# A change to a kernel

A Trainium2 kernel in raw Bass. Each change is traced through the code before it is run; then its result is given, and at the end why.

## The inputs

From the reference program:

~~~python
D_MODEL = 1024
BATCH = 1
SEQ = 256
DEPTH = 2
N_A_LAYERS = DEPTH // 2
N_B_LAYERS = DEPTH - N_A_LAYERS
PLE_DIM = 256
SSM_DIM = D_MODEL
SSM_GROUP_DIM = 16
SSM_GROUPS = SSM_DIM // SSM_GROUP_DIM
SSM_STATE = 64
SSM_CHUNK = 128
N_HEADS = 8
HEAD_DIM = 64
Q_BLOCK = 128
REL_BUCKETS = 32
REL_MAX_EXACT = REL_BUCKETS // 2
REL_MAX_DIST = 128
D_FF = 2816
CONV_WIDTH = 3
NEG_INF = -1e30
EPS = 1e-6
A_HEADS = 8
A_KV_HEADS = 2
A_WIDTH = A_HEADS * HEAD_DIM
A_KV_WIDTH = A_KV_HEADS * HEAD_DIM
IDX_HEADS = 4
IDX_DIM = 64
IDX_SCALE = (IDX_HEADS * IDX_DIM) ** -0.5
TOPK_MAX = 256
POOL_WINDOWS = (2, 4, 8, 16)
POOL_GROUP = 128
POOL_WIDTH = POOL_GROUP * len(POOL_WINDOWS)
EVEN_MIX_WIDTH = A_WIDTH + POOL_WIDTH
EVEN_IN_COLS = A_WIDTH + 2 * A_KV_WIDTH + IDX_HEADS * IDX_DIM + IDX_DIM + IDX_HEADS + POOL_WIDTH
C_HEADS = 16
C_WIDTH = C_HEADS * HEAD_DIM
D_FF_2 = -(-8 * D_MODEL // (3 * 256)) * 256
N_EVEN = (DEPTH + 1) // 2
N_ODD = DEPTH // 2
def setup_inputs(seed=0):
    out = dict(first_inputs(seed))
    for name, value in second_inputs(seed + 1).items():
        if name != "x":
            out[name + "_2"] = value
    return out
def setup_inputs(seed=0):
    import zlib
    import numpy as np
    out = dict(_drawn_inputs(seed))
    spreads = {}
    factors = {'ssm_norm': 3.835,
     'ssm_lambda_re': 8.0,
     'lambda_q1': 3.418,
     'lambda_k1': 4.62,
     'lambda_q2': 2.94,
     'lambda_k2': 4.326,
     'ple_norm': 3.691,
     'ev_q_norm_g_2': 8.0,
     'ev_k_norm_g_2': 8.0}
    for name, (base, spread) in spreads.items():
        noise = np.random.default_rng([zlib.crc32(name.encode()), seed]).standard_normal(out[name].shape)
        drawn = base * np.exp(spread * noise) if base else spread * noise
        out[name] = __import__('jax').numpy.asarray(drawn.astype(out[name].dtype))
    for name, factor in factors.items():
        out[name] = (out[name] * factor).astype(out[name].dtype)
    return out
~~~

## The kernel

This version passes the check below. Parts that the changes do not touch are left out, as marked.

~~~python
import math
from contextlib import ExitStack
import numpy as np
import concourse.bass as bass
from concourse import mybir
P = 128
D = 1024
T = 256
KT = D // P
TT = T // P
FF = 2816
STEPS = FF // (2 * P)
GROUPS, GDIM, STATE = 64, 16, 64
PAIRS = GROUPS // 2
HEADS, HD = 8, 64
# ... lines 16 to 23 left out
RING = 6
SPLIT = 3
# ... lines 26 to 28 left out
START, BANK, N_SLOTS, _u = {}, {}, 0, 0
for _name, _n in STAGES:
    START[_name], BANK[_name] = N_SLOTS, _u
    N_SLOTS += _n
    _u += {"ffn": 2 * STEPS, "ple": 4}.get(_name[:3], _n)
UNITS = ["ssm", "s5", "ffn0", "ple0", "kv", "q", "diff", "ffn1", "ple1", "even", "mixed", "ffn2",
         "odd", "stick", "ffn3"]
UNIT = {n: i for i, n in enumerate(UNITS)}
SET = dict(ssm=2, s5=1, ffn0=0, ple0=0, kv=1, q=0, diff=1, ffn1=0, ple1=0, even=1, mixed=1,
           ffn2=0, odd=0, stick=1, ffn3=0)
GAINS = ["ssm", "ffn0", "ple0", "kv", "q", "ffn1", "ple1", "even", "ffn2", "odd", "ffn3"]
# ... lines 40 to 46 stand in the diff
N_COLS = _c
MIX = 15264
class Count:
    def __init__(self, sem):
        self.sem, self.n, self.i, self.per = sem, 0, None, 0
    def value(self):
        return self.n if self.i is None else self.i * self.per + self.n
    def enter(self, i, per):
        self.i, self.per, self.base = i, per, self.n
    def leave(self, turns):
        assert self.n - self.base == self.per, (self.n - self.base, self.per)
        self.n, self.i = self.base + self.per * turns, None
class Counts:
    def __init__(self, eng, sems):
        self.eng, self.sems, self.c = eng, sems, {}
    def of(self, name):
        if name not in self.c:
            self.c[name] = Count(self.sems(name))
        return self.c[name]
    def up(self, ins, name):
        c = self.of(name)
        c.n += 1
        ins.then_inc(c.sem, 1)
    def up_and_wait(self, ins, name):
        self.up(ins, name)
        self.eng.wait_ge(self.of(name).sem, self.of(name).value())
    def tell(self, name):
        c = self.of(name)
        c.n += 1
        self.eng.sem_inc(c.sem, 1)
    def wait(self, name, k=1):
        c = self.of(name)
        c.n += k
        self.eng.wait_ge(c.sem, c.value())
    def enter(self, i, **per):
        for name, k in per.items():
            self.of(name).enter(i, k)
        self.looped = list(per)
    def leave(self, turns):
        for name in self.looped:
            self.of(name).leave(turns)
def program(nc, a, out):
# ... lines 89 to 91 left out
    with ctx:
        def sb(name, shape, dt=f32):
            return ctx.enter_context(nc.sbuf_tensor(name, shape, dt))
# ... lines 95 to 98 left out
        sq = sb("sq", [P, KT, T])
# ... lines 100 to 103 left out
        mix = sb("mix", [P, MIX])
# ... lines 105 to 109 left out
        acc = ctx.enter_context(nc.psum_tensor("acc", [P, 4, 512], f32))
        up = [ctx.enter_context(nc.psum_tensor(f"up{i}", [P, 2, T], f32)) for i in range(2)]
        aux = [ctx.enter_context(nc.psum_tensor(f"aux{i}", [P, 512], f32)) for i in range(2)]
        eps, neg_lam, sub_g, lam_e = little[:, 0:1], little[:, 1:2], little[:, 2:3], little[:, 3:5]
        def pcol(name, lo=0, n=None):
            s, e = COLS[name]
            return par[:, s + lo:(s + lo + n) if n else e]
        ident, ones = pcol("ident"), pcol("ones")
# ... lines 118 to 120 left out
        def sem(name):
            if name not in sems:
                sems[name] = ctx.enter_context(nc.semaphore(name))
# ... lines 124 to 130 stand in the diff
            for shape in sizes:
                n = int(np.prod(shape))
                v = mix[:, at:at + n]
                if len(shape) == 2:
                    v = v.rearrange("p (a b) -> p a b", a=shape[0])
                if len(shape) == 3:
                    v = v.rearrange("p (a b c) -> p a b c", a=shape[0], b=shape[1])
                views.append(v)
                at += n
            assert at <= MIX, at
            return views
# ... lines 142 to 146 left out
        s_m = s5_area[:, 0].rearrange("p k t -> p (k t)").rearrange(
            "p (m e k t) -> p m e k t", m=4, e=2, k=2)
# ... lines 149 to 163 stand in the diff
        def by_chunk(v):
            return v.rearrange("p e k (c t) -> p e (k c) t", c=2)
# ... lines 166 to 169 left out
        def hi(name):
            return opnd[SET[name]][:, 0]
        def lo(name):
            return opnd[SET[name]][:, 1]
        block = ctx.enter_context(nc.Block())
        @block.sync
        def _(sp):
            def load(r, slot):
                sp.dma_start(ring[:, r], a["stream"][slot].rearrange("a p n -> (a p) n")).then_inc(ring_full[r], 16)
            sp.dma_start(par[:], a["par"]).then_inc(dma["par"], 16)
            sp.dma_start(x[:], a["x"]).then_inc(dma["x"], 16)
            for s in range(RING):
                load(s, slice(s, s + 1))
            turns = N_SLOTS // RING - 1
            with sp.Fori(0, turns) as i:
                for r in range(RING):
                    sp.wait_ge(sem("w_ready"), i * RING + (r + 1))
                    load(r, bass.ds(i * RING + (RING + r), 1))
            for s in range(RING * (turns + 1), N_SLOTS):
                sp.wait_ge(sem("w_ready"), s - RING + 1)
# ... lines 190 to 196 left out
        def _(pool):
            c = Counts(pool, sem)
            def low_part(s, k=0):
                c.wait("w_hi_ready")
                r, b = (s + k) % RING, (s + k) % SPLIT
                c.up(nc.gpsimd.tensor_tensor(w_lo[:, b], ring[:, r], w_hi[:, b].bitcast(f32), ALU.subtract),
                     "w_ready")
            c.wait("w_hi_ready")
            c.wait("w_ready")
# ... lines 206 to 219 left out
            for n in range(2 * KT + 1):
                if n < 2 * KT:
                    sums(n)
                if n == KT:
                    low_part(START["glu"])
                if n:
# ... lines 226 to 240 stand in the diff
            A = nc.scalar.activation
            ahead = [0]
            def high_part(s, i=None):
                dyn = 0 if i is None else i
                act.wait_ge(ring_full[s % RING], dyn * 16 + 16 * (s // RING + 1))
                if s >= SPLIT:
                    act.wait_ge(sem("mm_done"), dyn * RING + (s - SPLIT + 1))
# ... lines 248 to 257 left out
            def from_psum(name, m, src, buf, scale=1.0):
                b = buf[:, m % 2]
                if m >= 2:
                    act.wait_ge(sem("lo_ready"), KT * UNIT[name] + m - 1)
                c.up_and_wait(A(b, src, ACT.Copy, scale=scale), "act_step")
                c.up(A(hi(name)[:, m], b, ACT.Copy), "hi_ready")
            def rms(tokens=False):
                nc.scalar.preload_act_table_set("natural_log_exp_and_others")
                c.wait("ssq")
                c.up_and_wait(A(rstd[:], aux[1][:, 0:T], ACT.Ln, scale=1.0 / D, bias=eps), "act_step")
                c.up(A(rstd[:], rstd[:], ACT.Exp, scale=-0.5), "rstd")
                if tokens:
                    c.up_and_wait(A(tok[:, 2:4], aux[0][:, 0:2], ACT.Ln, scale=1.0 / D, bias=eps), "act_step")
# ... lines 271 to 308 left out
            act.wait_ge(sem("mm_done"), 3)
# ... lines 310 to 312 left out
                act.wait_ge(sem("up_free"), m // 2 + 1)
# ... lines 314 to 329 left out
                act.wait_ge(sem("mm_done"), s + 1)
                c.up(A(f_gg[:, 0], up[m % 2][:, 1], ACT.Sigmoid), "gated")
                operand_tile("ffn0", m)
            def ffn(l, end):
# ... lines 334 to 347 left out
                turns = 4 if end else 3
# ... lines 349 to 363 left out
            def pe_operand(l):
                act.wait_ge(dma[f"pe{l}"], 16)
# ... lines 366 to 380 left out
            def residual(name, S):
# ... lines 382 to 395 stand in the diff
                b = n % 2
                for e in range(2):
                    L = lbuf[:, b].rearrange("p (c k) -> p c k", c=2)[:, e, 0:nk]
                    c.up(A(L, L, ACT.Exp, bias=st[:, 40 + 2 * b + e:41 + 2 * b + e],
                           accum_out=st[:, 44 + 2 * b + e:45 + 2 * b + e]), "exps")
            def attn_copy(n, at, per):
                nk = n % 2 + 1
                c.wait("at_ps")
                src = up[n % 2][:].rearrange("p a t -> p (a t)").rearrange("p (j k q) -> p j k q", j=per, k=4 // per)
                for j in range(per):
                    t = (n // 2) % 2
                    dst = at[:, per * t + j].rearrange("p (k q) -> p k q", k=2)[:, 0:nk, (n % 2) * P:(n % 2) * P + P]
                    c.up(A(dst, src[:, j, 0:nk], ACT.Copy), "at_sb")
            act.dma_start(f_pe[:, 0:2], a["p0"]).then_inc(dma["pe0"], 16)
# ... lines 410 to 412 left out
            S = START["kvq"]
# ... lines 414 to 419 stand in the diff
            act.wait_ge(dma["bias_w"], 16)
# ... lines 421 to 447 stand in the diff
            ffn(1, "ple1")
            ple(1, ["even"])
            S = START["evin"]
            high_parts_to(S + 2)
            c.wait("mix_free")
# ... lines 453 to 477 stand in the diff
            high_parts_to(S + 2)
            c.wait("mix_free")
            act.dma_start(k_mask, a["stickmask"]).then_inc(dma["stickmask"], 16)
            act.dma_start(k_tri, a["tri"]).then_inc(dma["stickmask"], 16)
# ... lines 482 to 486 left out
            for n in range(STICKS + 5):
                if n < STICKS:
                    c.wait("z_sb")
                    t = k_t[:, n % 2]
                    c.up_and_wait(A(t, k_z[:, n % 4], ACT.Abs), "act_step")
                    c.up_and_wait(A(t, t, ACT.Exp, scale=-1.0), "act_step")
# ... lines 493 to 506 left out
        def _(dve):
            c = Counts(dve, sem)
            V = nc.vector
            def step(ins):
                c.up_and_wait(ins, "dve_step")
# ... lines 512 to 517 left out
            def low_of(name, m, buf):
                c.wait("hi_ready")
                c.up(V.tensor_tensor(lo(name)[:, m], buf[:, m % 2], hi(name)[:, m].bitcast(f32), ALU.subtract),
                     "lo_ready")
# ... lines 522 to 527 left out
            def over_rms(dst, u):
                c.up_and_wait(V.tensor_tensor(dst, up[u][:], rstd[:].unsqueeze(1).broadcast_to([P, 2, T]), ALU.mult),
                              "up_free")
# ... lines 531 to 546 left out
            step(V.tensor_tensor(tok[:, 0:2], pcol("lam")[:, 0:2], pcol("lam")[:, 2:4], ALU.mult))
            c.up(V.tensor_scalar(sub_g, pcol("subln"), 1.0 - LAM_INIT, None, ALU.mult), "lam_prod")
# ... lines 549 to 565 left out
            c.up(V.tensor_tensor(w_lo[:, 0], ring[:, 0], w_hi[:, 0].bitcast(f32), ALU.subtract), "w_ready")
# ... lines 567 to 609 left out
                dve.wait_ge(sem("mm_done"), START["w_in"] + s + 1)
# ... lines 611 to 627 left out
            def s5_scans(n):
# ... lines 629 to 639 left out
                end = z[:, :, :, P - 1]
# ... lines 641 to 686 left out
            def ffn(l, end):
# ... lines 688 to 693 left out
                def tile(s, k, u, i, n, parity, part):
                    dve.wait_ge(sem("mm_done"), s + k + 1 if i is None else i * 6 + (s + k + 1))
                    us = f_u[:, 0:2, 2:258]
                    if conv:
                        over_rms(us, u)
                        for t in range(2):
# ... lines 700 to 708 left out
                            ins = V.scalar_tensor_tensor(f_c[:, t], f_u[:, t, 0:256], w4[0], f_c[:, t], ALU.mult, ALU.add)
# ... lines 710 to 749 left out
            def ple(l, ends):
                S = START[f"ple{l}"]
                u0 = BANK[f"ple{l}"]
                c.wait("rstd")
                for g in range(4):
                    b = 2 * (g % 2)
                    dve.wait_ge(sem("mm_done"), S + (0 if g == 0 else g + 1) + 1)
                    over_rms(f_u[:, b:b + 2, 2:258], (u0 + g) % 2)
                    c.tell("ple_u")
                    if g == 0:
                        dve.wait_ge(sem("mm_done"), S + 2)
# ... lines 761 to 763 left out
                    for e in range(2):
                        m = 2 * g + e
                        c.up_and_wait(V.tensor_tensor(x[:, m], x[:, m], f_c[:, b + e], ALU.add), "x_ready")
# ... lines 767 to 773 left out
            def residual(name, S, u0):
                for g in range(4):
                    dve.wait_ge(sem("mm_done"), S + g + 1)
                    for e in range(2):
                        m = 2 * g + e
                        c.up_and_wait(V.tensor_tensor(x[:, m], x[:, m], up[(u0 + g) % 2][:, e], ALU.add), "x_ready")
# ... lines 780 to 783 left out
            def values(s, u, dst, n):
# ... lines 785 to 801 stand in the diff
                b = n % 2
# ... lines 803 to 805 left out
                c.up_and_wait(V.scalar_tensor_tensor(L, S2, HD ** -0.5, bias.unsqueeze(1).broadcast_to([P, 2, nk]),
                                                     ALU.mult, ALU.add), "scores_read")
                c.up(V.tensor_reduce(st[:, 40 + 2 * b:42 + 2 * b], L, AX.X, ALU.max, negate=True), "neg_max")
            def softmax_tail(n, lbuf, abuf, st, diff):
# ... lines 810 to 826 left out
                dve.wait_ge(sem("probs"), c.of("probs").value())
# ... lines 828 to 830 left out
            S, u0 = START["kvq"], BANK["kvq"]
# ... lines 832 to 838 left out
            def diff_normed(n):
# ... lines 840 to 868 stand in the diff
            ple(1, ["even"])
            S, u0 = START["evin"], BANK["evin"]
            c.wait("rstd_tok")
            dve.wait_ge(sem("mm_done"), S + 1)
# ... lines 873 to 876 left out
            c.tell("up_free")
# ... lines 878 to 884 stand in the diff
                                                         ALU.mult, ALU.mult), "qk_ready")
                else:
# ... lines 887 to 912 stand in the diff
                c.wait("idx_ps")
                step(V.tensor_copy(sc, e_causal[:, qb, 0:nk]))
                for h in range(4):
                    rel = acc[:, h, 0:nk]
# ... lines 917 to 936 stand in the diff
            S, u0 = START["qkv"], BANK["qkv"]
# ... lines 938 to 942 left out
            for n in range(8):
                dve.wait_ge(sem("mm_done"), S + 5 + n)
                dst = (k_k if n % 2 == 0 else k_q)[:, 2 * (n // 2):2 * (n // 2) + 2]
                over_rms(dst, (u0 + 4 + n) % 2)
                c.tell("stick_qk")
            dve.wait_ge(dma["stickmask"], 32)
# ... lines 949 to 973 left out
        def _(pe):
            c = Counts(pe, sem)
            MM = nc.tensor.matmul
            used = [0]
            def slot_ready(s, i=None):
                pe.wait_ge(sem("w_ready"), s + 1 if i is None else i * 6 + (s + 1))
# ... lines 980 to 983 left out
                    pe.wait_ge(sem("up_free"), u - 1 if i is None else i * 4 + (u - 1))
# ... lines 985 to 989 left out
            def up_slot(name, s, i=None, fresh=False, tiles=2):
                slot_ready(s, i)
                o = bank(i)
                b = s % SPLIT
                for k in range(KT):
                    if fresh:
                        c.wait("hi_ready")
                        c.wait("lo_ready")
                    for m in range(tiles):
                        w = slice((2 * k + m) * P, (2 * k + m + 1) * P)
                        ins = three(o[:, m], w_hi[:, b, w], w_lo[:, b, w], hi(name)[:, k], lo(name)[:, k],
                                    k == 0 and m == 0, k == KT - 1)
                c.up(ins, "mm_done")
# ... lines 1003 to 1058 left out
            def s5_out(n):
# ... lines 1060 to 1063 left out
                for part, order in ((0, (0, 1)), (1, (1, 0))):
                    for e in range(2):
                        q = 2 * b + e
                        for k in range(2):
                            ins = MM(aux[m % 2][32 * q:32 * q + 32, 0:T], s_c[:, order[k], 2 * n + e],
                                     s_p[:, part, e, k], start=(part == 0 and k == 0), stop=(part == 1 and k == 1),
                                     tile_position=(0, 32 * q), skip_group_check=True)
# ... lines 1071 to 1111 left out
            def ple(l):
# ... lines 1113 to 1116 left out
                c.wait("pe_ready", 2)
                ins = down_slot(S + 1, 6, True, True)
# ... lines 1119 to 1142 stand in the diff
                if n >= 2:
                    c.wait("at_sb", per)
                for j in range(per):
                    for k in range(nk):
                        o = 4 // per * j + k
                        ins = nc.tensor.transpose(up[n % 2][:, o // 2, (o % 2) * P:(o % 2 + 1) * P],
                                                  abuf[:, n % 2, j * T + k * P:j * T + (k + 1) * P], ident)
                c.up(ins, "at_ps")
# ... lines 1151 to 1158 left out
            pe.wait_ge(dma["bias_oh"], 16)
# ... lines 1160 to 1162 left out
            token_slot("kv", S + 1)
            token_slot("kv", S + 2)
# ... lines 1165 to 1180 stand in the diff
                    c.wait("scores_read")
                for e in range(2):
                    r = slice(HD * e, HD * e + HD)
                    ins = MM(acc[:, 2 * (n % 2) + e, 0:P * (qb + 1)], d_q[r, h, qb * P:(qb + 1) * P],
                             d_k[r, h, 0:P * (qb + 1)], start=True, stop=True)
                c.up(ins, "scores")
# ... lines 1187 to 1218 stand in the diff
                up_slot("diff", S + g, fresh=(g == 0))
            ffn(1, "ffn1")
            ple(1)
            S = START["evin"]
# ... lines 1223 to 1239 stand in the diff
                for h in range(4):
                    r = slice(HD * (h % 2), HD * (h % 2) + HD)
                    ins = MM(acc[:, h, 0:P * (qb + 1)],
# ... lines 1243 to 1255 stand in the diff
                    c.wait("scores_read")
                for e in range(2):
                    r = slice(HD * e, HD * e + HD)
                    ins = MM(acc[:, 2 * (n % 2) + e, 0:P * (qb + 1)], e_q[r, h, qb * P:(qb + 1) * P],
# ... lines 1260 to 1274 stand in the diff
                        MM(o[:, 0:T], e_v[:, 0, HD * e:HD * e + HD], at[:, 0:T], start=True, stop=False,
                           tile_position=(0, HD * e), skip_group_check=True)
# ... lines 1277 to 1288 stand in the diff
            token_slot("odd", S, fresh=True)
            rms(True)
# ... lines 1291 to 1295 left out
            pe.wait_ge(dma["stickmask"], 32)
            c.wait("stick_qk", 8)
            for n in range(STICKS + 4):
# ... lines 1299 to 1314 left out
                if n >= 4:
                    h = n - 4
# ... lines 1317 to 1323 stand in the diff
                    ins = MM(o[:, P:T], k_v[:, 1, h * HD:(h + 1) * HD], k_a[:, h % 2, T:T + P], start=False,
                             stop=True, tile_position=(0, r), skip_group_check=True)
# ... lines 1326 to 1335 stand in the diff
    if w.shape[1] < 256:
        w = np.pad(w, ((0, 0), (0, 256 - w.shape[1])))
# ... lines 1338 to 1349 left out
def _stream(i):
    s = [_up(c) for c in _pieces(i["ssm_w_in"][0])]
    glu = i["ssm_w_glu"][0]
# ... lines 1353 to 1366 left out
    q, k, v, qi, ki, wi, u = (w[:, a:b] for a, b in [(0, 512), (512, 640), (640, 768), (768, 1024), (1024, 1088),
                                                     (1088, 1092), (1092, 1604)])
# ... lines 1369 to 1375 stand in the diff
    s += [_up(c) for c in _pieces(w[:, 2 * D:])] + qk(w[:, D:2 * D], w[:, :D])
# ... lines 1377 to 1391 left out
def _layout(i):
# ... lines 1393 to 1400 left out
                      i["norm_mix_g_2"][1], i["norm_ffn_g_2"][1]])
# ... lines 1402 to 1416 stand in the diff
    b = np.zeros((4, 32, 2, KT, P), f)
    cc = np.zeros((P, 2, PAIRS, 32), f)
# ... lines 1419 to 1428 left out
    q, k = np.arange(P)[:, None], np.arange(T)[None, :]
# ... lines 1430 to 1435 stand in the diff
    a["tri"] = (np.arange(P)[:, None] >= np.arange(P)[None, :]).astype(f)
# ... lines 1437 to 1451 left out
~~~

## The check

Each version is built for the chip and then run in the instruction-level simulator with its race detector on. The run must end, and the outputs must be finite and agree with the reference within bounds. A version can fail by a data race, a semaphore race, a deadlock, NaN or inf, wrong values, a read of memory that it has not written, or a refusal by the build. The simulator fills memory that was never written with NaN and refuses most reads of bytes that still belong to an earlier tile. The race detector takes semaphore waits and drains, with what follows from them, as order. Queue order serves between TensorE's matmuls and transposes, except in the row-tile case below; on another engine it does not order a compute instruction's write after an earlier compute instruction's read, whatever the distance. It also counts as data races, when nothing orders them, two engines on one PSUM bank and 32-partition quadrant, reads included; two matmuls from different row tiles of one tiling mode into one bank and quadrant; and two Pool instructions in which different Q7 cores both read or both write the same 16 partitions, the cores being counted from each operand's start partition. A wait on an engine's compute instruction covers its earlier compute instructions. Most reads of SBUF or PSUM bytes last written under another tensor's name are refused, padding included.

## Change 1, to the kernel above

~~~diff
--- before.py
+++ after.py
@@ -40,7 +40,7 @@
 GAIN = {n: i for i, n in enumerate(GAINS)}
 COLS, _c = {}, 0
 for _name, _n in [("gain", len(GAINS) * KT), ("conv", 2 * 22 * 8), ("dskip", KT), ("qk", 2),
-                  ("subln", 1), ("evqk", 2), ("lam", 4), ("pscale", 4), ("ones", P), ("half", 2),
+                  ("subln", 1), ("evqk", 2), ("lam", 4), ("pscale", 4), ("ones", P),
                   ("ident", P)]:
     COLS[_name] = (_c, _c + _n)
     _c += _n
@@ -124,7 +124,7 @@
             return sems[name]
         ring_full = [sem(f"ring_full{i}") for i in range(RING)]
         DMAS = ["par", "x", "s5_par", "s5_mat", "s5_c", "s5_t", "pe0", "pe1", "bias_oh", "bias_w",
-                "bias_r", "causal", "stickmask", "outd"]
+                "bias_r", "halves", "causal", "stickmask", "outd"]
         dma = {n: sem(f"dma_{n}") for n in DMAS}
         def carve(*sizes):
             at, views = 0, []
@@ -149,15 +149,16 @@
         s_raw = s5_area[:, 1].rearrange("p k t -> p (k t)").rearrange(
             "p (a b c) -> p a b c", a=4, b=PAIRS)
         (f_u, f_c, f_gg, f_h, f_pe) = carve((4, 258), (4, T), (2, T), (2, T), (4, T))
-        (d_k, d_q, d_v, d_bias, d_tmp, d_sq, d_l, d_a, d_at, d_st) = carve(
+        (d_k, d_q, d_v, d_bias, d_tmp, d_sq, d_l, d_a, d_at, d_st, d_half) = carve(
             (KT, T), (KT, T), (TT, D), (HEADS, T), (3, 2 * T), (2, 2 * T), (2, 2 * T), (2, T),
-            (2, 2 * T), (64,))
+            (2, 2 * T), (64,), (P,))
         d_oh = mix[0:33, 0:384 + HEADS]
         (e_v, e_k, e_q, e_pl, e_tmp, e_sq, e_l, e_a, e_at, e_mask, e_causal, e_w, e_rel, e_st, e_m8,
-         e_out, e_pa, e_cnt, e_pw) = carve(
-            (TT, P), (T,), (4, T), (7, T), (3, 2 * T), (2, 2 * T), (2, 2 * T), (2, 2 * T), (4, 2 * T),
-            (2, T), (2, T), (TT, 4), (T,), (64,), (8,), (2, T), (4, 16 + T), (4, T), (4, P))
-        e_pb = mix[:, 3328:3328 + 4 * (16 + T)].rearrange("p (a b) -> p a b", a=4)
+         e_out, e_cnt, e_pw, e_half, e_u, e_pa) = carve(
+            (TT, P), (T,), (4, T), (3, T), (3, 2 * T), (2, 2 * T), (2, 2 * T), (2, 2 * T), (4, 2 * T),
+            (2, T), (2, T), (TT, 4), (T,), (64,), (8,), (2, T), (4, T), (4, P), (P,),
+            (4, 16 + T), (4, 16 + T))
+        e_pb = e_tmp.rearrange("p a b -> p (a b)")[:, 0:4 * (16 + T)].rearrange("p (a b) -> p a b", a=4)
         (k_k, k_q, k_v, k_mask, k_tri, k_z, k_t, k_b, k_a, k_out) = carve(
             (KT, T), (KT, T), (TT, D), (384,), (P,), (4, 384), (2, 384), (2, 384), (2, 384), (2, T))
         b_hi, b_lo = (v[:, START["w_in"] + 2].rearrange("p (r m c) -> p r m c", r=2, m=KT) for v in (w_hi, w_lo))
@@ -226,15 +227,30 @@
                     products(n - 1)
             for s in range(START["glu"] + 1, START["glu"] + SPLIT):
                 low_part(s)
-            first = START["glu"] + SPLIT
-            turns = (N_SLOTS - first) // RING
-            with pool.Fori(0, turns) as i:
-                c.enter(i, w_hi_ready=RING, w_ready=RING)
-                for k in range(RING):
-                    low_part(first, k)
-                c.leave(turns)
-            for s in range(first + turns * RING, N_SLOTS):
-                low_part(s)
+            def low_parts(first, end):
+                turns = (end - first) // RING
+                with pool.Fori(0, turns) as i:
+                    c.enter(i, w_hi_ready=RING, w_ready=RING)
+                    for k in range(RING):
+                        low_part(first, k)
+                    c.leave(turns)
+                for s in range(first + turns * RING, end):
+                    low_part(s)
+            low_parts(START["glu"] + SPLIT, START["evout"] + SPLIT)
+            c.wait("pool_in", 2)
+            src, dst = e_u, e_pb
+            for g in range(4):
+                wdt = 2 ** g
+                c.up_and_wait(nc.gpsimd.tensor_tensor(dst[:, g:, 16:], src[:, g:, 16:], src[:, g:, 16 - wdt:16 + T - wdt],
+                                                      ALU.add), "pool_step")
+                src, dst = dst, e_pa if g % 2 == 0 else e_pb
+            pool.wait_ge(dma["causal"], 48)
+            for g in range(4):
+                c.up(nc.gpsimd.tensor_tensor(e_cnt[:, g], e_cnt[:, g], (e_pa if g % 2 else e_pb)[:, g, 16:], ALU.mult),
+                     "pool_step")
+            pool.wait_ge(sem("pool_step"), c.of("pool_step").value())
+            c.up(nc.gpsimd.tensor_tensor(e_cnt, e_cnt, e_u[:, :, 16:], ALU.subtract), "pooled")
+            low_parts(START["evout"] + SPLIT, N_SLOTS)
         @block.scalar
         def _(act):
             c = Counts(act, sem)
@@ -382,14 +398,17 @@
                 for m in range(KT):
                     high_parts_to(S + m // 2 + 2)
                     operand_tile(name, m)
-            def norm_stats(n, tmp, sqb, st, src, deps):
-                if n < deps:
+            def head_norms(n, count, raw, sqb, first):
+                if n < count:
+                    if n >= 2:
+                        act.wait_ge(sem("qk_ready"), first + n - 1)
                     c.wait("hn_raw")
-                    c.up(A(sqb[:, n % 2], tmp[:, n % 3], ACT.Square), "hn_sq")
-                if 1 <= n <= deps:
+                    c.up(A(sqb[:, n % 2], raw[:, n % 3], ACT.Square), "hn_sq")
+                if 1 <= n <= count:
+                    b = sqb[:, (n - 1) % 2]
                     c.wait("hn_ssq")
-                    o = 16 * ((n - 1) % 2)
-                    c.up(A(st[:, o:o + 8], aux[0][:, o:o + 8], ACT.Sqrt, scale=1.0 / HD, bias=eps), "hn_rms")
+                    c.up_and_wait(A(b, acc[:, (n - 1) % 2], ACT.Ln, scale=1.0 / HD, bias=eps), "hn_ln")
+                    c.up(A(b, b, ACT.Exp, scale=-0.5), "hn_rstd")
             def softmax_exp(n, lbuf, st):
                 nk = P * (n % 2 + 1)
                 c.wait("neg_max")
@@ -414,6 +433,7 @@
             high_parts_to(S + 2)
             c.wait("mix_free")
             act.dma_start(d_oh, a["bias_oh"]).then_inc(dma["bias_oh"], 16)
+            act.dma_start(d_half, a["halves"]).then_inc(dma["halves"], 16)
             c.wait("bias_sb")
             act.dma_start(a["scratch"], d_sq[0:HEADS, 0, 0:384].unsqueeze(1).broadcast_to([HEADS, P, 384])).then_inc(dma["bias_w"], 16)
             rms(True)
@@ -421,27 +441,26 @@
             act.dma_start(d_bias, a["scratch_toeplitz"]).then_inc(dma["bias_r"], 16)
             for n in range(8 + 1):
                 high_parts_to(S + 4 + n + 2)
-                norm_stats(n, d_tmp, d_sq, d_st, None, 8)
+                head_norms(n, 8, d_tmp, d_sq, 0)
             high_parts_to(S + 14)
-            for n in range(2 * HEADS + 2):
+            for n in range(2 * HEADS + 7):
                 if n < 2 * HEADS:
                     softmax_exp(n, d_l, d_st)
-                if n >= 2:
-                    attn_copy(n - 2, d_at, 1)
-                if n >= 5 and n % 2:
+                if 3 <= n < 2 * HEADS + 3:
+                    attn_copy(n - 3, d_at, 1)
+                if n % 2 and 5 <= n < 2 * HEADS + 5:
                     h = (n - 5) // 2
                     c.wait("pv")
-                    c.up(A(sq[:, h], aux[h % 2][:, 0:T], ACT.Copy), "act_step")
+                    c.up(A(sq[:, h], aux[h % 2][:, 0:T], ACT.Copy), "o_raw")
                     c.up(A(d_q[:, h], aux[h % 2][:, 0:T], ACT.Square), "o_sq")
-            for h in (HEADS - 1,):
-                c.wait("pv")
-                c.up(A(sq[:, h], aux[h % 2][:, 0:T], ACT.Copy), "act_step")
-                c.up(A(d_q[:, h], aux[h % 2][:, 0:T], ACT.Square), "o_sq")
-            c.wait("o_ssq")
-            c.up(A(d_st[:, 0:16], acc[:, 0, 0:16], ACT.Sqrt, scale=1.0 / P, bias=eps), "o_rms")
-            for m in range(KT):
-                c.wait("o_norm")
-                c.up(A(hi("diff")[:, m], sq[:, m], ACT.Copy, scale=sub_g), "hi_ready")
+                if n % 2 and n >= 7:
+                    h = (n - 7) // 2
+                    c.wait("o_ssq")
+                    c.up_and_wait(A(d_q[:, h], aux[h % 2][:, T:2 * T], ACT.Ln, scale=1.0 / P, bias=eps), "o_ln")
+                    c.up(A(d_q[:, h], d_q[:, h], ACT.Exp, scale=-0.5), "o_rstd")
+                if n % 2 == 0 and n >= 8:
+                    c.wait("o_norm")
+                    c.up(A(hi("diff")[:, n // 2 - 4], sq[:, n // 2 - 4], ACT.Copy, scale=sub_g), "hi_ready")
             residual("ffn1", START["wo"])
             act.dma_start(f_pe[:, 0:2], a["p1"]).then_inc(dma["pe1"], 16)
             pe_operand(1)
@@ -453,25 +472,24 @@
             act.dma_start(e_causal, a["causal"]).then_inc(dma["causal"], 16)
             act.dma_start(e_cnt, a["count"]).then_inc(dma["causal"], 16)
             act.dma_start(e_pw, a["pool_w"]).then_inc(dma["causal"], 16)
+            act.dma_start(e_half, a["halves"]).then_inc(dma["halves"], 16)
             rms(True)
             for n in range(3 + 1):
                 high_parts_to(S + 1 + n + 2)
-                norm_stats(n, e_tmp, e_sq, e_st, None, 3)
+                head_norms(n, 3, e_tmp, e_sq, 8)
             high_parts_to(S + 9)
+            for n in range(8 + 5):
+                if n < 8:
+                    softmax_exp(n, e_l, e_st)
+                if 3 <= n < 11:
+                    attn_copy(n - 3, e_at, 2)
+                if n >= 6 and n % 2 == 0:
+                    c.wait("pv")
+                    h = n // 2 - 3
+                    from_psum("mixed", h, aux[h % 2][:, 0:T], e_out)
             for m in range(4):
                 c.wait("pool_ps")
-                from_psum("mixed", m, aux[m % 2][:, 0:T], e_out, pcol("pscale", m, 1))
-            for n in range(8 + 2):
-                if n < 8:
-                    softmax_exp(n, e_l, e_st)
-                if n >= 2:
-                    attn_copy(n - 2, e_at, 2)
-                if n >= 5 and n % 2:
-                    c.wait("pv")
-                    h = (n - 5) // 2
-                    from_psum("mixed", 4 + h, aux[h % 2][:, 0:T], e_out)
-            c.wait("pv")
-            from_psum("mixed", 7, aux[1][:, 0:T], e_out)
+                from_psum("mixed", 4 + m, acc[:, m, 0:T], e_out, pcol("pscale", m, 1))
             residual("ffn2", START["evout"])
             ffn(2, "odd")
             S = START["qkv"]
@@ -785,17 +803,13 @@
                 dve.wait_ge(sem("mm_done"), s + 1)
                 for t in range(TT):
                     step(V.tensor_scalar(dst[:, t], up[u][:, t, 0:n], tok[:, 2 + t:3 + t], None, ALU.mult))
-            def head_norm(n, count, S, u0, tmp, st, last):
+            def head_norm(n, count, S, u0, tmp, last):
                 if n < count:
                     dve.wait_ge(sem("mm_done"), S + n + 1)
                     over_rms(tmp[:, n % 3].rearrange("p (a t) -> p a t", a=2), (u0 + n) % 2)
                     c.tell("hn_raw")
-                if 1 <= n <= count:
-                    o = 16 * ((n - 1) % 2)
-                    c.wait("hn_rms")
-                    c.up(V.reciprocal(st[:, o + 8:o + 16], st[:, o:o + 8]), "hn_rstd")
                 if n >= 2:
-                    c.wait("hn_bc")
+                    c.wait("hn_rstd")
                     last(n - 2)
             def softmax_head(n, lbuf, st, bias):
                 nk = P * (n % 2 + 1)
@@ -840,29 +854,30 @@
                 dst = (d_k if n % 2 == 0 else d_q)[:, 2 * (n // 2):2 * (n // 2) + 2]
                 c.up_and_wait(V.scalar_tensor_tensor(dst, d_tmp[:, n % 3].rearrange("p (a t) -> p a t", a=2),
                                                      pcol("qk", n % 2, 1),
-                                                     acc[:, n % 2].rearrange("p (a t) -> p a t", a=2),
+                                                     d_sq[:, n % 2].rearrange("p (a t) -> p a t", a=2),
                                                      ALU.mult, ALU.mult), "qk_ready")
             for n in range(8 + 2):
-                head_norm(n, 8, S + 4, u0 + 4, d_tmp, d_st, diff_normed)
+                head_norm(n, 8, S + 4, u0 + 4, d_tmp, diff_normed)
             dve.wait_ge(dma["bias_r"], 16)
-            for n in range(2 * HEADS + 1):
+            for n in range(2 * HEADS + 7):
                 if n < 2 * HEADS:
                     h = n // 2
                     bias = d_bias[:, h, 0:T] if n % 2 else d_bias[:, h, P:T]
                     softmax_head(n, d_l, d_st, bias)
-                if n >= 1:
+                if 1 <= n <= 2 * HEADS:
                     softmax_tail(n - 1, d_l, d_a, d_st, True)
+                if n % 2 and n >= 7:
+                    h = (n - 7) // 2
+                    c.wait("o_raw")
+                    c.wait("o_rstd")
+                    c.up(V.tensor_tensor(sq[:, h], sq[:, h], d_q[:, h], ALU.mult), "o_norm")
+                if n % 2 == 0 and n >= 8:
+                    h = n // 2 - 4
+                    dve.wait_ge(sem("o_norm"), h + 1)
+                    c.wait("hi_ready")
+                    c.up(V.scalar_tensor_tensor(lo("diff")[:, h], sq[:, h], sub_g, hi("diff")[:, h].bitcast(f32),
+                                                ALU.mult, ALU.subtract), "lo_ready")
             c.wait("at_ps", 2)
-            c.wait("o_rms")
-            c.up(V.reciprocal(d_st[:, 16:32], d_st[:, 0:16]), "o_rstd")
-            for m in range(KT):
-                if m % 2 == 0:
-                    c.wait("o_bc")
-                c.up_and_wait(V.tensor_tensor(sq[:, m], sq[:, m], acc[:, m // 2, (m % 2) * T:(m % 2) * T + T],
-                                              ALU.mult), "o_norm")
-                c.wait("hi_ready")
-                c.up(V.scalar_tensor_tensor(lo("diff")[:, m], sq[:, m], sub_g, hi("diff")[:, m].bitcast(f32),
-                                            ALU.mult, ALU.subtract), "lo_ready")
             residual("ffn1", START["wo"], BANK["wo"])
             pe_operand()
             ffn(1, "ple1")
@@ -878,7 +893,7 @@
             c.wait("rstd")
             def even_normed(n):
                 src = e_tmp[:, n % 3].rearrange("p (a t) -> p a t", a=2)
-                bc = acc[:, n % 2].rearrange("p (a t) -> p a t", a=2)
+                bc = e_sq[:, n % 2].rearrange("p (a t) -> p a t", a=2)
                 if n == 0:
                     step(V.tensor_copy(e_pl[:, 0], src[:, 1]))
                     c.up_and_wait(V.scalar_tensor_tensor(e_k, src[:, 0], pcol("evqk", 0, 1), bc[:, 0],
@@ -887,26 +902,13 @@
                     c.up_and_wait(V.scalar_tensor_tensor(e_q[:, 2 * n - 2:2 * n], src, pcol("evqk", 1, 1), bc,
                                                          ALU.mult, ALU.mult), "qk_ready")
             for n in range(3 + 2):
-                head_norm(n, 3, S + 1, u0 + 1, e_tmp, e_st, even_normed)
-            for n in range(3):
-                dve.wait_ge(sem("mm_done"), S + 5 + n)
-                over_rms(e_pl[:, 1 + 2 * n:3 + 2 * n], (u0 + 4 + n) % 2)
-                if n == 0:
-                    c.tell("idx_ready")
-            step(V.memset(e_pa[:, :, 0:16], 0.0))
-            step(V.memset(e_pb[:, :, 0:16], 0.0))
-            step(V.tensor_copy(e_pa[:, :, 16:], e_pl[:, 3:7]))
-            src, dst = e_pa, e_pb
-            for g in range(4):
-                wdt = 2 ** g
-                step(V.tensor_tensor(dst[:, g:, 16:], src[:, g:, 16:], src[:, g:, 16 - wdt:16 + T - wdt], ALU.add))
-                src, dst = dst, src
+                head_norm(n, 3, S + 1, u0 + 1, e_tmp, even_normed)
+            for b in (e_u, e_pa, e_pb):
+                step(V.memset(b[:, :, 0:16], 0.0))
+            dve.wait_ge(sem("mm_done"), S + 5)
+            over_rms(e_pl[:, 1:3], (u0 + 4) % 2)
+            c.tell("idx_ready")
             dve.wait_ge(dma["causal"], 48)
-            for g in range(4):
-                step(V.tensor_tensor(e_cnt[:, g], e_cnt[:, g], (e_pa if g % 2 else e_pb)[:, g, 16:], ALU.mult))
-            c.up_and_wait(V.tensor_tensor(e_cnt, e_cnt, e_pl[:, 3:7], ALU.subtract), "pooled")
-            for m in range(4):
-                low_of("mixed", m, e_out)
             for qb in range(2):
                 nk = P * (qb + 1)
                 sc = e_mask[:, qb, 0:nk]
@@ -917,20 +919,23 @@
                     step(V.tensor_scalar(e_rel[:, 0:nk], rel, 0.0, e_w[:, qb, h:h + 1], ALU.max, ALU.mult))
                     step(V.tensor_tensor(sc, sc, e_rel[:, 0:nk], ALU.add))
                 c.tell("idx_read")
+                dve.wait_ge(sem("mm_done"), S + 6 + qb)
+                over_rms(e_u[:, 2 * qb:2 * qb + 2, 16:], (u0 + 5 + qb) % 2)
+                c.tell("pool_in")
                 for _ in range(SEL // 8):
                     step(V.max(e_m8, sc))
                     step(V.match_replace(sc, e_m8, sc, TAKEN))
                 step(V.tensor_scalar(sc, sc, TAKEN / 2, NEG, ALU.is_gt, ALU.mult))
                 step(V.tensor_tensor(sc, sc, e_causal[:, qb, 0:nk], ALU.add))
-            for n in range(8 + 1):
+            for n in range(8 + 4):
                 if n < 8:
                     softmax_head(n, e_l, e_st, e_mask[:, n % 2, 0:P * (n % 2 + 1)])
-                if n >= 1:
+                if 1 <= n <= 8:
                     softmax_tail(n - 1, e_l, e_a, e_st, False)
-                if n >= 6 and n % 2 == 0:
-                    low_of("mixed", 4 + (n - 6) // 2, e_out)
-            low_of("mixed", 6, e_out)
-            low_of("mixed", 7, e_out)
+                if n >= 7 and n % 2:
+                    low_of("mixed", (n - 7) // 2, e_out)
+            for m in range(3, KT):
+                low_of("mixed", m, e_out)
             residual("ffn2", START["evout"], BANK["evout"])
             ffn(2, "odd")
             c.tell("mix_free")
@@ -1119,24 +1124,11 @@
                 c.up(ins, "mm_done")
                 for g in range(1, 4):
                     up_slot(f"ple{l}", S + g + 1)
-            def head_stats(n, sqb):
+            def head_stats(n, sqb, half):
                 c.wait("hn_sq")
-                for e in range(2):
-                    for t in range(TT):
-                        col = 16 * (n % 2) + 4 * t + 2 * e
-                        ins = MM(aux[0][:, col:col + 2], sqb[:, n % 2, e * T + t * P:e * T + (t + 1) * P],
-                                 pcol("half"), start=True, stop=True)
-                c.up(ins, "hn_ssq")
-            def head_bc(n, st):
-                c.wait("hn_rstd")
-                for e in range(2):
-                    for t in range(TT):
-                        col = 16 * (n % 2) + 8 + 4 * t + 2 * e
-                        for g in range(2):
-                            ins = MM(acc[HD * g:HD * g + HD, n % 2, e * T + t * P:e * T + (t + 1) * P],
-                                     st[:, col + g:col + g + 1].broadcast_to([P, HD]), ident, start=True, stop=True,
-                                     tile_position=(0, HD * g))
-                c.up(ins, "hn_bc")
+                if n >= 2:
+                    c.wait("hn_ln")
+                c.up(MM(acc[:, n % 2], half, sqb[:, n % 2], start=True, stop=True), "hn_ssq")
             def transposes(n, abuf, per):
                 nk = n % 2 + 1
                 c.wait("probs")
@@ -1165,16 +1157,14 @@
             token_slot("kv", S + 3)
             c.wait("hi_ready", 8)
             c.wait("lo_ready", 8)
-            for n in range(8 + 2):
+            pe.wait_ge(dma["halves"], 16)
+            for n in range(8 + 1):
                 if n < 8:
                     up_slot("kv" if n % 2 == 0 else "q", S + 4 + n)
-                if n >= 2:
-                    if n >= 4:
-                        c.wait("qk_ready")
-                    head_bc(n - 2, d_st)
-                if 1 <= n <= 8:
-                    head_stats(n - 1, d_sq)
-            c.wait("qk_ready", 2)
+                if n >= 1:
+                    head_stats(n - 1, d_sq, d_half)
+            c.wait("hn_ln", 2)
+            c.wait("qk_ready", 8)
             def diff_scores(n):
                 h, qb = n // 2, n % 2
                 if n >= 2:
@@ -1187,32 +1177,24 @@
             def diff_values(h):
                 pe.wait_ge(sem("at_sb"), 2 * h + 2)
                 if h >= 2:
-                    pe.wait_ge(sem("o_sq"), h - 1)
+                    pe.wait_ge(sem("o_ln"), h - 1)
                 ins = head_values(h, aux[h % 2], d_v[:, :, h * P:(h + 1) * P], d_at[:, h % 2], P)
                 c.up(ins, "pv")
-            for n in range(2 * HEADS + 3):
+            for n in range(2 * HEADS + 5):
                 if n < 2 * HEADS:
                     diff_scores(n)
-                if 2 <= n < 2 * HEADS + 2:
-                    transposes(n - 2, d_a, 1)
-                if n >= 4 and n % 2 == 0:
-                    diff_values(n // 2 - 2)
-            c.wait("o_sq", HEADS)
+                if 3 <= n < 2 * HEADS + 3:
+                    transposes(n - 3, d_a, 1)
+                if n % 2 and n >= 5:
+                    diff_values((n - 5) // 2)
+                if n % 2 == 0 and n >= 6:
+                    h = n // 2 - 3
+                    c.wait("o_sq")
+                    c.up(MM(aux[h % 2][:, T:2 * T], ones, d_q[:, h], start=True, stop=True), "o_ssq")
+            c.wait("o_sq")
+            c.up(MM(aux[1][:, T:2 * T], ones, d_q[:, HEADS - 1], start=True, stop=True), "o_ssq")
             c.wait("scores_read", 2)
-            for h in range(HEADS):
-                for t in range(TT):
-                    ins = MM(acc[:, 0, 2 * h + t:2 * h + t + 1], d_q[:, h, t * P:(t + 1) * P], ones[:, 0:1],
-                             start=True, stop=True)
-            c.up(ins, "o_ssq")
-            c.wait("o_rstd")
             c.wait("at_sb", 2)
-            for m in range(KT):
-                for t in range(TT):
-                    ins = MM(acc[:, m // 2, (m % 2) * T + t * P:(m % 2) * T + (t + 1) * P],
-                             d_st[:, 16 + 2 * m + t:17 + 2 * m + t].broadcast_to([P, P]), ident,
-                             start=True, stop=True)
-                if m % 2:
-                    c.up(ins, "o_bc")
             S = START["wo"]
             assert used[0] == BANK["wo"]
             for g in range(4):
@@ -1223,17 +1205,14 @@
             assert used[0] == BANK["evin"]
             token_slot("even", S, fresh=True)
             rms(True)
-            up_slot("even", S + 1)
-            for n in range(1, 6):
+            pe.wait_ge(dma["halves"], 32)
+            for n in range(4):
                 up_slot("even", S + 1 + n)
-                if 2 <= n <= 4:
-                    if n == 4:
-                        c.wait("qk_ready")
-                    head_bc(n - 2, e_st)
-                if n <= 3:
-                    head_stats(n - 1, e_sq)
+                if n:
+                    head_stats(n - 1, e_sq, e_half)
+            c.wait("hn_ln", 2)
             c.wait("idx_ready")
-            c.wait("qk_ready", 2)
+            c.wait("qk_ready")
             for qb in range(2):
                 if qb:
                     c.wait("idx_read")
@@ -1243,13 +1222,10 @@
                              e_pl[r, 1 + h // 2, qb * P:(qb + 1) * P], e_pl[r, 0, 0:P * (qb + 1)],
                              start=True, stop=True)
                 c.up(ins, "idx_ps")
-                if qb == 0:
-                    c.wait("pooled")
-                    for g in range(4):
-                        if g >= 2:
-                            c.wait("hi_ready")
-                        c.up(MM(aux[g % 2][:, 0:T], e_pw[:, g], e_cnt[:, g], start=True, stop=True), "pool_ps")
+                up_slot("even", S + 5 + qb)
+            c.wait("qk_ready", 2)
             c.wait("idx_read")
+            pe.wait_ge(sem("up_free"), BANK["evout"])
             def even_scores(n):
                 h, qb = n // 2, n % 2
                 if n >= 2:
@@ -1260,15 +1236,16 @@
                              e_k[r, 0:P * (qb + 1)], start=True, stop=True)
                 c.up(ins, "scores")
             at0 = 2 * HEADS
-            for n in range(8 + 3):
+            for n in range(8 + 4):
                 if n < 8:
                     even_scores(n)
-                if 2 <= n < 10:
-                    transposes(n - 2, e_a, 2)
-                if n >= 4 and n % 2 == 0:
-                    h = n // 2 - 2
+                if 3 <= n < 11:
+                    transposes(n - 3, e_a, 2)
+                if n >= 5 and n % 2:
+                    h = (n - 5) // 2
                     pe.wait_ge(sem("at_sb"), at0 + 4 * (h + 1))
-                    c.wait("hi_ready")
+                    if h >= 2:
+                        pe.wait_ge(sem("hi_ready"), KT * UNIT["mixed"] + h - 1)
                     for e in range(2):
                         o = aux[h % 2][HD * e:HD * e + HD]
                         at = e_at[:, 2 * (h % 2) + e]
@@ -1277,12 +1254,16 @@
                         ins = MM(o[:, P:T], e_v[:, 1, HD * e:HD * e + HD], at[:, T + P:2 * T], start=False, stop=True,
                                  tile_position=(0, HD * e), skip_group_check=True)
                     c.up(ins, "pv")
+                if n == 9:
+                    c.wait("scores_read", 2)
+                    c.wait("pooled")
+                    for m in range(4):
+                        c.up(MM(acc[:, m, 0:T], e_pw[:, m], e_cnt[:, m], start=True, stop=True), "pool_ps")
             S = START["evout"]
             assert used[0] == BANK["evout"]
-            c.wait("hi_ready", 2)
-            c.wait("lo_ready", 8)
+            c.wait("at_sb", 4)
             for g in range(4):
-                up_slot("mixed", S + g)
+                up_slot("mixed", S + g, fresh=(g == 0))
             ffn(2, "ffn2")
             S = START["qkv"]
             assert used[0] == BANK["qkv"]
@@ -1317,7 +1298,7 @@
                     m, r = h // 2, HD * (h % 2)
                     c.wait("a_sb")
                     if h % 2 == 0 and m >= 2:
-                        c.wait("hi_ready")
+                        pe.wait_ge(sem("hi_ready"), KT * UNIT["stick"] + m - 1)
                     o = aux[m % 2][r:r + HD]
                     MM(o[:, 0:T], k_v[:, 0, h * HD:(h + 1) * HD], k_a[:, h % 2, 0:T], start=True, stop=False,
                        tile_position=(0, r), skip_group_check=True)
@@ -1326,10 +1307,8 @@
                     c.up(ins, "stick_pv")
             S = START["out"]
             assert used[0] == BANK["out"]
-            c.wait("hi_ready", 2)
-            c.wait("lo_ready", 8)
             for g in range(4):
-                up_slot("stick", S + g)
+                up_slot("stick", S + g, fresh=(g == 0))
             ffn(3, "ffn3")
 def _up(*cols):
     w = np.concatenate(cols, axis=1)
@@ -1369,7 +1348,7 @@
     q = np.concatenate([q[:, c * 64:(c + 1) * 64] for t in range(4) for c in (t, t + 4)], axis=1)
     s += [_up(v, wi), _up(k, ki, ki), _up(q[:, :256]), _up(q[:, 256:]), _up(qi), _up(u[:, :256]), _up(u[:, 256:])]
     w = i["ev_w_out_2"][0]
-    w = np.concatenate([w[512:]] + [w[c * 64:(c + 1) * 64] for t in range(4) for c in (t, t + 4)], axis=0)
+    w = np.concatenate([w[c * 64:(c + 1) * 64] for t in range(4) for c in (t, t + 4)] + [w[512:]], axis=0)
     s += [_up(c) for c in _pieces(w)]
     s += _ffn_slots(i["ffn_w1_2"][0], i["ffn_w3_2"][0], i["ffn_w2_2"][0])
     w = i["od_w_qkv_2"][0]
@@ -1402,15 +1381,13 @@
     cw = np.concatenate([i["ffn_conv_w"], i["ffn_conv_b"][:, None]], axis=1).reshape(2, 4, 2, 22, P)
     cw = cw.transpose(4, 0, 3, 2, 1).reshape(P, -1)
     col = lambda v: np.concatenate([v, v])[:, None]
-    half = np.zeros((P, 2), f)
-    half[:64, 0] = half[64:, 1] = 1.0
     lam = np.zeros((P, 4), f)
     for j, n in enumerate(["lambda_q1", "lambda_q2", "lambda_k1", "lambda_k2"]):
         lam[:64, j] = i[n][0]
     a["par"] = np.concatenate([
         _features(gains).reshape(P, -1), cw, _features(i["ssm_d"][0]), col(i["k_norm"]), col(i["q_norm"][0]),
         i["subln"][0][:, None], col(i["ev_k_norm_g_2"][0]), col(i["ev_q_norm_g_2"][0]), lam,
-        i["ev_pool_scale_2"][0].reshape(4, P).T, np.ones((P, P), f), half, np.eye(P, dtype=f)], axis=1)
+        i["ev_pool_scale_2"][0].reshape(4, P).T, np.ones((P, P), f), np.eye(P, dtype=f)], axis=1)
     pairs = lambda v: v.reshape(PAIRS, P).T
     dt = np.repeat(i["ssm_log_dt"][0][:, None], STATE, axis=1)
     a["s5_par"] = np.stack([pairs(i["ssm_lambda_re"][0]), pairs(i["ssm_lambda_im"][0]), pairs(dt)], axis=1)
@@ -1430,6 +1407,7 @@
     a["causal"] = np.stack([np.where(k <= q + P * j, 0, NEG) for j in range(2)], axis=1).astype(f)
     cnt = np.stack([1.0 / np.minimum(np.arange(1, T + 1), w) for w in (2, 4, 8, 16)]).astype(f)
     a["count"] = np.broadcast_to(cnt, (P, 4, T))
+    a["halves"] = np.kron(np.eye(2), np.ones((HD, HD))).astype(f)
     a["pool_w"] = i["ev_pool_w_2"][0].transpose(1, 0, 2)
     s_, q_ = np.arange(P)[:, None], np.arange(T)[None, :]
     a["stickmask"] = np.concatenate([np.where(s_ < q_, 0, NEG), np.where(s_ < q_[:, :P], 0, NEG)], axis=1).astype(f)
~~~

### Trace

1. The diff in order.
 - COLS drops "half".
 - DMAS gains "halves".
 - carve adds d_half, e_half, e_u and e_pa; e_pb becomes a view of e_tmp.
 - Pool: low_parts is split around a new pooling section (pool_in, pool_step, pooled).
 - ACT: head_norms replaces norm_stats (Ln/Exp, acc banks 0 and 1, semaphores hn_ln, hn_rstd, qk_ready). The diff loop now runs range(23) with o_raw, o_sq, o_ln, o_rstd. The even loop runs range(13), pooling last.
 - DVE: head_norm, the diff loop range(23), e_u/pool_in, the even loop range(12).
 - PE: head_stats uses a 128x128 half matrix; diff loop range(2*HEADS+5) with a per-head o_ssq in aux[h%2][T:2T]; even loop range(12) with pool_ps in acc; out and evout use fresh operands.
 - Host: row order of ev_w_out, a["halves"], par without half.

2. Space. d views: 2048*4 + 1536 + 1024 + 1024 + 512 + 1024 + 64 + 128 = 13504 floats. e views: 256+256+1024+768+1536+1024+1024+1024+2048+512+512+8+256+64+8+512+1024+512+128+1088+1088 = 14672. Both are under MIX = 15264. e_pb takes 1088 of e_tmp's 1536.

3. COLS and par. The host array drops half at the same place, between the ones and the eye, so ident still lands on its columns. Consistent.

4. head_norms, diff side. ACT squares n into sqb[n%2]. For n=2 it waits qk_ready >= 1, so diff_normed(0) has read the slot; for n=7 it waits >= 6, which is diff_normed(5). PE head_stats(n) writes acc bank n%2 and for n>=2 waits one more hn_ln: n=2 waits 1, n=7 waits 6, then `c.wait("hn_ln", 2)` gives 8 against 8 Ln instructions. The operands are fp32 SBUF, 512 moving columns into one bank, which is the PSUM limit the Trainium skill's tensor engine page gives. d_half is covered by `pe.wait_ge(dma["halves"], 16)`.

5. Could that pipeline lock? DVE step n reads hn_rstd(n-2), which ACT makes at its step n-1. ACT step n needs qk_ready n-1, made by DVE at step n, after it told hn_raw for n. PE head_stats(n-1) needs only hn_sq from ACT step n-1. Each edge points backwards, and qk_ready sums to 8 on PE. No cycle.

6. The maths: block ones sum over each 64-partition half, so acc[p, j] is already the broadcast sum. exp(-0.5*ln(s/HD+eps)) is its rsqrt, and diff_normed now reads d_sq at n%2. Same value as before.

7. Diff loop, shared buffers. diff_scores(0) writes banks 0 and 1 after hn_ln 8, so ACT's reads of them are done. attn_copy(2h) runs at ACT step 2h+3 into d_at slot h%2; pv(h-2) was awaited at step 2h+1. aux[h%2] is rewritten by diff_values(h) after o_ln >= h-1, i.e. Ln(h-2), which follows Copy and Square of h-2. The o_ssq matmul into the same bank waits o_sq for h, and Square follows Copy on ACT, so no read of that bank is open. Square writes d_q[:, h] only after pv(h), behind both score matmuls of head h. These orders hold.

8. Diff loop, DVE against ACT. ACT: o_sq at odd n, 5 <= n < 21, so n = 5, 7, ..., 19, h = 0..7: eight increments. o_ssq waits at odd n = 7..21: eight. o_norm waits at even n = 8..22: eight. DVE: o_norm at odd 7..21, lo_ready at even 8..22: eight each. These agree.

9. Diff loop, PE counts. HEADS = 8, so `for n in range(2 * HEADS + 5)` runs n = 0..20.
 - transposes(n-3): n = 3..18, sixteen.
 - diff_values((n-5)//2): n = 5, ..., 19, h = 0..7, eight.
 - `if n % 2 == 0 and n >= 6`: n = 6 gives h=0, n = 12 gives h=3, n = 18 gives h=6, and n = 20 gives h=7. That is eight passes, each with `c.wait("o_sq")`, thresholds 1..8.
 Is n=20 really inside? 2*8+5 = 21, last index 20: it is.

10. After the loop stands a further `c.wait("o_sq")` and then `c.up(MM(aux[1][:, T:2 * T], ones, d_q[:, HEADS - 1]...), "o_ssq")`. Counts.wait adds 1 and waits on the total, so it waits o_sq >= 9. Head 7 has been served already at n=20, so this one is a repeat. Who could supply a ninth? The only printed increment is ACT's Square with "o_sq", eight times. The replaced code waited `c.wait("o_sq", HEADS)` in all and used absolute thresholds h-1, so PE's count started at zero and the left-out lines raise nothing here.

11. Consequence traced. PE stops at o_sq >= 9. ACT gets eight o_ssq from n=6..20, finishes its diff loop, and reaches residual("ffn1"), whose operands rest on x_ready from DVE. DVE finishes hi/lo for "diff", then in residual waits mm_done for START["wo"]+1. That increment belongs to `up_slot("diff", S + g, ...)`, behind PE's wait. No engine can raise o_sq again, on any schedule.

12. Could something earlier fail? The Pool's first low_parts segment only continues the old pattern with another end; its pool_in section is not reached before this point. sq[:, h] is written by ACT, scaled by DVE after o_raw and o_rstd, and copied by ACT after o_norm. hi("diff") shares set 1 with "kv", whose matmuls all precede the scores. No open access is met before the stop.

13. Later parts, briefly. The even side's hn_ln sums to 3 more and qk_ready to 11, matching three even_normed increments. The e_pb memset follows the last e_tmp read, which is waited through qk_ready. e_half waits 32. The host row order matches "mixed" 0-3 for heads and 4-7 for pool. Nothing there supplies the missing increment.

14. Weighing: the one certain fault is the ninth o_sq wait on TensorE, met on every schedule after the eighth head. The space, the head norms and the aux bank sharing closed with their own lines. The forecast is a hang in the diff attention of this version.

Verdict before the run: it deadlocks (chance of passing: 3 in 100).

### Result

The version deadlocked.

~~~text
DeadlockException: Deadlock detected!
simulate(): machine quiescent with 16 timeline(s) still parked — deadlock:
  The program has branches, so an instruction said to be still to come may never run.
  Core 0: PE is stuck at I-8349 (Matmult, kernel.py:1195): o_sq (Sem174) is 8 and must be >= 9. Everything found on this core that adds to it has run; ACT I-1002 (Activation, kernel.py:455) is the last in program order.
  Core 0: SP is stuck at I-12981 (FusedRegOps, just before kernel.py:179): w_ready (Sem121) is 65 and must be >= 66. PL 
~~~

## Trying a fix

Step 10 found it. The message shows PE parked at `o_sq` 8, needing 9; head 7 is already served inside the loop, so the `c.wait("o_sq")` and `MM` behind it are a repeat. Both lines must go; SP's `w_ready` wait for 66 follows from PE's stop.

~~~diff
--- before.py
+++ after.py
@@ -1192,6 +1192,4 @@
                     c.wait("o_sq")
                     c.up(MM(aux[h % 2][:, T:2 * T], ones, d_q[:, h], start=True, stop=True), "o_ssq")
-            c.wait("o_sq")
-            c.up(MM(aux[1][:, T:2 * T], ones, d_q[:, HEADS - 1], start=True, stop=True), "o_ssq")
             c.wait("scores_read", 2)
             c.wait("at_sb", 2)
~~~

TensorE then takes eight `o_sq` waits and gives eight `o_ssq`, which match ScalarE's eight of each, so `wo` is reached. The `scores_read` and `at_sb` tails still close at 16. The risk lies in what the hang hid: the split of the Pool loop, whose first part likely needs ScalarE's splits up to slot `evin` + 9, and the pooling in `e_pb` and `acc`. The printed counts there close, so a pass is more likely than not. Chance of passing: 80 in 100.

The patched version passed the check.

The run confirms that both loops drain and that the rest of the kernel agrees with the reference in the simulator; the patched version was not run on a chip. The patch cures the fault and gives up nothing of the change, since the removed `MM` repeated head 7. "Both lines must go" is too strong: the tail could stay if the loop were `range(2 * HEADS + 4)`, whose last index, 19, still holds `diff_values(7)`.

## Why change 1 failed

A wait on a semaphore that each increment raises by 1, as here `o_sq`, needs as many increments as its threshold, and `Counts.wait` adds `k`, which is one by default, to the threshold at each `c.wait`. Before the change, the single `c.wait("o_sq", HEADS)` after the loop asked for eight in all, and `diff_values` used the absolute threshold `h - 1`, which raises no count. The repeated matmul's `o_ssq` had no reader either, so deleting both lines loses no result. On a chip the wait could not be met either, and the Trainium skill's page on debugging hangs names unsatisfiable semaphore waits as a cause. Not run on a chip.

The trace in hindsight. Steps 9 and 10 decided it, and step 11's account of the stall fits the message. Step 5 is false where it says head_stats(n-1) "needs only hn_sq": for arguments of 2 and more it also takes `c.wait("hn_ln")`, as step 4 had counted. That edge goes back to an earlier Ln, so no cycle follows. Step 1 misreads one name in the `carve` hunk: `e_pa` was already carved and only moves. Step 11 credits DVE with "hi/lo", but ScalarE's Copy writes `hi("diff")` and VectorE only `lo("diff")`. None of these slips touches the verdict. The totals of 13504 and 14672 floats in step 2 hold on recounting. The passing run of the patched version found no fault in the even side, pooling or bank sharing of steps 7, 12 and 13. Step 11's ScalarE side of `residual` rested partly on left-out lines, but the finding did not need it.

To carry over. When a per-item step is moved into a skewed software-pipelined loop and a tail is kept for the last item, list the loop's last index and the item it serves, then compare the total waits with the total increments of each semaphore.
